# A change to a kernel

A Trainium2 kernel in raw Bass. Each change is traced through the code before it is run; then its result is given, and at the end why.

## The inputs

From the reference program:

~~~python
D_MODEL = 1024
BATCH = 1
SEQ = 1024
DEPTH = 2
GRID_W = 64
CTX_LEN = 256
HEAD_DIM = 64
ATT_WIDTH = D_MODEL // 2
ATT_HEADS = ATT_WIDTH // HEAD_DIM
LRU_WIDTH = D_MODEL // 2
LRU_BLOCKS = 8
LRU_BLOCK = LRU_WIDTH // LRU_BLOCKS
LRU_CONV = 4
LRU_PAD = (2, 1)
LRU_C = 8.0
IN_WIDTH_EVEN = 3 * ATT_WIDTH + 2 * LRU_WIDTH
WIN_ROWS_MAX = 8
WIN_COLS = 16
Q_ROWS = 2
SC_WIDTH = D_MODEL
SC_CONV = 3
SC_PAD = (1, 1)
FFN_HIDDEN = ((8 * D_MODEL + 3 * 256 - 1) // (3 * 256)) * 256
N_EVEN = (DEPTH + 1) // 2
N_ODD = DEPTH // 2
EPS = 1e-6
kernel_name = "hybrid_na_rglru_shortconv_dit"
_drawn_inputs = setup_inputs
def setup_inputs(seed: int = 0) -> dict:
    key = jax.random.key(seed)
    ks = iter(jax.random.split(key, 32))
    D = D_MODEL
    f32 = jnp.float32
    def nrm(shape, s):
        return s * jax.random.normal(next(ks), shape, f32)
    u = jax.random.uniform(next(ks), (N_EVEN, 2, LRU_WIDTH), f32, minval=0.9, maxval=0.999)
    p = u ** (1.0 / LRU_C)
    lam = jnp.log(p) - jnp.log1p(-p)
    return {
        "x": nrm((BATCH, SEQ, D), 1.0),
        "c": nrm((BATCH, D), 1.0),
        "ctx": nrm((BATCH, CTX_LEN, D), 1.0),
        "c_ctx": nrm((D,), 1.0),
        "mod_w": nrm((DEPTH, D, 6 * D), D ** -0.5),
        "mod_b": nrm((DEPTH, 6 * D), 0.02),
        "norm1_g": 1.0 + nrm((DEPTH, D), 0.05),
        "norm2_g": 1.0 + nrm((DEPTH, D), 0.05),
        "ffn_w_gu": nrm((DEPTH, D, 2 * FFN_HIDDEN), D ** -0.5),
        "ffn_w_down": nrm((DEPTH, FFN_HIDDEN, D), FFN_HIDDEN ** -0.5),
        "e_w_in": nrm((N_EVEN, D, IN_WIDTH_EVEN), D ** -0.5),
        "e_w_out": nrm((N_EVEN, ATT_WIDTH + LRU_WIDTH, D), (ATT_WIDTH + LRU_WIDTH) ** -0.5),
        "e_conv_w": nrm((N_EVEN, LRU_CONV, LRU_WIDTH), LRU_CONV ** -0.5),
        "e_conv_b": nrm((N_EVEN, LRU_WIDTH), 0.02),
        "e_lru_wr": nrm((N_EVEN, 2, LRU_BLOCKS, LRU_BLOCK, LRU_BLOCK), LRU_BLOCK ** -0.5),
        "e_lru_br": nrm((N_EVEN, 2, LRU_WIDTH), 0.02),
        "e_lru_wi": nrm((N_EVEN, 2, LRU_BLOCKS, LRU_BLOCK, LRU_BLOCK), LRU_BLOCK ** -0.5),
        "e_lru_bi": nrm((N_EVEN, 2, LRU_WIDTH), 0.02),
        "e_lru_lam": lam,
        "e_rpb": nrm((N_EVEN, ATT_HEADS, 2 * WIN_ROWS_MAX - 1, 2 * WIN_COLS - 1), 0.1),
        "o_w_in": nrm((N_ODD, D, 3 * SC_WIDTH), D ** -0.5),
        "o_conv_w": nrm((N_ODD, SC_CONV, SC_WIDTH), SC_CONV ** -0.5),
        "o_w_out": nrm((N_ODD, SC_WIDTH, D), SC_WIDTH ** -0.5),
        "final_g": 1.0 + nrm((D,), 0.05),
    }
def setup_inputs(seed=0):
    import zlib
    import numpy as np
    out = dict(_drawn_inputs(seed))
    spreads = {}
    factors = {'norm2_g': 2.744, 'e_lru_br': 8.0, 'e_lru_bi': 8.0, 'e_rpb': 8.0}
    for name, (base, spread) in spreads.items():
        noise = np.random.default_rng([zlib.crc32(name.encode()), seed]).standard_normal(out[name].shape)
        drawn = base * np.exp(spread * noise) if base else spread * noise
        out[name] = jnp.asarray(drawn.astype(out[name].dtype))
    for name, factor in factors.items():
        out[name] = (out[name] * factor).astype(out[name].dtype)
    return out
~~~

## The kernel

This version passes the check below. Parts that the changes do not touch are left out, as marked.

~~~python
from contextlib import ExitStack
import concourse.bass as bass
from concourse import mybir
ALU = mybir.AluOpType
ACT = mybir.ActivationFunctionType
AX_X = mybir.AxisListType.X
F32 = mybir.dt.float32
F32R = mybir.dt.float32r
P = 128
EPS = 1e-6
FAR = 1e30
GRID = 64
# ... lines 13 to 16 left out
        self.eng, self.sem, self.n, self.base = eng, sem, 0, 0
# ... lines 18 to 26 left out
def backbone(nc, t):
    x, context, out = t["x"], t["ctx"], t["out"]
    _, SEQ, D = x.shape
    CTX = context.shape[1]
    FT = D // P
    TT = SEQ // P
    CT = CTX // P
    KEYS = CTX + SEQ
    LT = t["e_conv_b"].shape[1] // P
    HID = t["ffn_w_down"].shape[1]
    ROUNDS = HID // (2 * P)
    _, HEADS, NR, NC = t["e_rpb"].shape
    MODS = 6
    SH1, SC1, G1, SH2, SC2, G2 = range(MODS)
    assert (SEQ, D, CTX, LT, HEADS, NR, NC) == (2 * HALF, 1024, 256, 4, 8, 15, 31)
    es = ExitStack()
    with es:
        def sem(name):
            return es.enter_context(nc.semaphore(name))
        def keep(name, shape, dt=F32):
            return es.enter_context(nc.sbuf_tensor(name, shape, dt))
        def at(kb, name, shape, dt=F32):
            with ExitStack() as s:
                if kb:
                    s.enter_context(nc.sbuf_tensor("below_" + name, [P, int(kb * 256)], F32))
                return s.enter_context(nc.sbuf_tensor(name, shape, dt))
        h_spill = nc.dram_tensor("h_spill", (P, FT, SEQ), F32, kind="Internal").ap()
# ... lines 54 to 66 stand in the diff
        low_all = at(92.25, "low_all", [P, HEADS * TT])
        sums = at(92.5, "sums", [P, HEADS * TT])
        inv = at(92.75, "inv", [P, HEADS * TT])
        inv_rows = at(93, "inv_rows", [P, HALF])
        x_rms = at(0, "x_rms", [P, FT, SEQ])
        act_hi = keep("act_hi", [P, FT, SEQ], F32R)
        mod_ring = at(0, "mod_ring", [P, 8, UNIT])
        act_lo = keep("act_lo", [P, FT, SEQ], F32R)
        w_hi4 = keep("w_hi4", [P, 4, UNIT], F32R)
        w_lo4 = keep("w_lo4", [P, 4, UNIT], F32R)
        raw = keep("raw", [P, 2, UNIT])
        ident = keep("ident", [P, P])
        ones = keep("ones", [P, P])
        mod_bias = keep("mod_bias", [P, 2 * MODS, FT])
        mods = keep("mods", [P, 2 * MODS, FT])
        mods_ctx = keep("mods_ctx", [P, 2, FT])
        par = keep("par", [P, 124])
        cond = keep("cond", [P, FT, 2])
        gains = keep("gains", [P, 5, FT])
# ... lines 86 to 98 left out
        h = at(0, "h", [P, FT, SEQ])
# ... lines 100 to 112 left out
        far_rows = at(96, "far_rows", [P, HEADS * NR * GRID * GRID // (4 * P)])
        rpb_neg = at(99.75, "rpb_neg", [HEADS * NR, NC])
        hid_hi = at(64, "hid_hi", [P, 2, SEQ], F32R)
        hid_lo = at(72, "hid_lo", [P, 2, SEQ], F32R)
        silu_g = at(80, "silu_g", [P, 2, HALF])
        hid_f = at(84, "hid_f", [P, 2, HALF])
        mod_in_f = at(88, "mod_in_f", [P, 2, UNIT])
        mod_acc_f = at(60, "mod_acc_f", [P, UNIT])
        z_hi = at(64, "z_hi", [P, 2, SEQ], F32R)
        z_lo = at(72, "z_lo", [P, 2, SEQ], F32R)
        cg_sb = at(80, "cg_sb", [P, 2, HALF])
        conv_t = [at(84, "conv_t0", [P, SEQ]), at(96.25, "conv_t1", [P, SEQ])]
        z_f = at(88, "z_f", [P, 2, HALF])
        t_pad = at(92, "t_pad", [P, SEQ + 2])
        gain_row = at(96.25, "gain_row", [P, D])
        fin_rows = [at(kb, f"fin_rows{j}", [P, D]) for j, kb in enumerate((88, 92, 52, 56))]
        lru_r = at(0, "lru_r", [P, 2, KEYS])
        lru_i = at(10, "lru_i", [P, 2, KEYS])
        lru_q = at(20, "lru_q", [P, 2, KEYS])
        gate_w = at(30, "gate_w", [P, 4, P])
# ... lines 133 to 138 stand in the diff
        xc_lo = at(68, "xc_lo", [P, KEYS + 6], F32R)
        xc_hi = at(25, "xc_hi", [P, KEYS], F32R)
        gate_hi = at(96, "gate_hi", [P, 4, P], F32R)
        gate_lo = at(66, "gate_lo", [P, 4, P], F32R)
        x_conv = at(73.5, "x_conv", [P, KEYS])
        ctx_hi = at(80, "ctx_hi", [P, FT, CTX], F32R)
        ctx_lo = at(88, "ctx_lo", [P, FT, CTX], F32R)
        EDGE = 14 * GRID
        MID = 10 * GRID
        MID0 = EDGE + CTX
        WIDE = MID + CTX
        assert WIDE == 896 and WIDE <= UNIT
        q_st = at(0, "q_st", [P, 2, SEQ], F32R)
        k_hi = at(8, "k_hi", [P, 2, KEYS], F32R)
        k_lo = at(18, "k_lo", [P, 2, KEYS], F32R)
        probs = [at(28 + 3.5 * j, f"probs{j}", [P, WIDE]) for j in range(3)]
        pt_hi = [pt_hi0, at(38.5, "pt_hi1", [P, 4, 7, P], F32R)]
        pt_lo = [pt_lo0, at(52.5, "pt_lo1", [P, 4, 7, P], F32R)]
        bias_t = at(66.5, "bias_t", [P, 2, MID0 + MID])
        v_st = [at(80.5, "v_even", [P, 2, TT + CT, P], F32R), at(90.5, "v_odd", [P, 2, TT + CT, P], F32R)]
        k_raw0 = at(85.5, "k_raw0", [P, KEYS])
        q_raw0 = at(95.5, "q_raw0", [P, SEQ])
# ... lines 161 to 177 left out
        s_x = [sem(f"x_landed{j}") for j in range(TT + CT)]
        s_xp, s_xsq, s_xstd, s_xinv = sem("x_placed"), sem("x_squared"), sem("x_rms_ready"), sem("x_inverse_ready")
        s_xm, s_xma = sem("x_modulated_by_dve"), sem("x_modulated_by_act")
        s_mod = [sem(f"mod_landed{j}") for j in range(8)]
        s_modmm, s_modrow, s_modt, s_modset = sem("mod_summed"), sem("mod_row_by_act"), sem("mod_turned"), sem("mod_set")
        s_modrow_d = sem("mod_row_by_dve")
        s_mu = (sem("mod_unit_landed0"), sem("mod_unit_landed1"))
        s_mp = [sem(f"mod_part_landed{j}") for j in range(4)]
        s_macc, s_mfin, s_mset = sem("mod_unit_added"), sem("mod_totals_ready"), sem("mod_vector_set")
        s_const = sem("constants_ready")
        s_raw = (sem("raw_landed0"), sem("raw_landed1"))
        s_hi, s_split = sem("unit_hi"), sem("unit_split")
        s_sq, s_sum, s_ss, s_sqrt, s_rstd = sem("squared"), sem("summed"), sem("sumsq_in_psum"), sem("rms_ready"), sem("diag_ready")
        s_bc, s_scal, s_nhi, s_norm = sem("rstd_spread"), sem("scaled_ready"), sem("normed_hi"), sem("norm_done")
        s_spill, s_reload = sem("h_spilled"), [sem(f"h_reloaded{j}") for j in range(3)]
        s_proj, s_projev = sem("proj_done"), sem("proj_evacuated")
        s_qk = sem("qk_stored")
        s_pad, s_conv = sem("pads_zero"), sem("x_convolved")
        s_gw, s_gwz = sem("gate_w_landed"), sem("gate_w_zero")
# ... lines 197 to 206 stand in the diff
        s_preset = sem("bias_preset")
        s_bstep = sem("pool_step")
        s_vst, s_vraw, s_vp = [sem(f"v_stored{j}") for j in range(5)], sem("v_landed"), sem("v_split")
        s_hraw, s_hd, s_hstep = sem("qk_landed"), sem("qk_split"), sem("qk_hi")
        s_sc, s_min, s_exp = sem("scores_done"), sem("min_ready"), sem("probs_ready")
        s_inv, s_spread, s_invr = sem("inverse_sums_ready"), sem("inverse_spread"), sem("inverse_rows_ready")
        s_pt = sem("probs_turned")
        s_pth, s_ptl = sem("turned_hi"), sem("turned_lo")
        s_pv, s_moved, s_fold = sem("pv_done"), sem("y_low_part_moved"), sem("y_folded")
        s_yf, s_yh, s_yl = sem("y_scaled"), sem("y_hi"), sem("y_lo")
        s_out, s_hup = sem("out_done"), sem("h_updated")
        s_gu, s_silu, s_hidf = sem("gate_up_done"), sem("silu_ready"), sem("hidden_ready")
        s_hidh, s_hid = sem("hidden_hi"), sem("hidden_split")
        s_sg, s_cg, s_t = sem("short_done"), sem("cg_ready"), sem("t_ready")
        s_zf, s_zh, s_z = sem("z_ready"), sem("z_hi_ready"), sem("z_split")
        s_tz, s_grow = sem("t_pads_zero"), sem("gain_row_landed")
        s_fturn, s_fsq, s_fstd = sem("fin_turned"), sem("fin_squared"), sem("fin_rms_ready")
        s_fta, s_fpart = sem("fin_first_half_turned"), sem("fin_first_half_squared")
        s_fscale, s_fin = sem("fin_scale_ready"), sem("fin_row_ready")
# ... lines 226 to 228 left out
        def alone(eng):
            eng.sem_inc(s_alone, 1)
# ... lines 231 to 243 left out
        def window(b):
            lo = [min(max(r - 4, 0), SEQ // GRID - 8) for r in (2 * b, 2 * b + 1)]
# ... lines 246 to 248 left out
        STEPS = TT * HEADS
        BLOCKS = STEPS // 4
# ... lines 251 to 303 left out
        def _(sp):
# ... lines 305 to 360 left out
            inner = bass.AP(tensor=rpb_wide.tensor, offset=8 * GRID, ap=[[GRID * GRID, HEADS * NR], [GRID + 1, GRID - 15], [1, 16]])
            sp.dma_start(inner, rpb_neg[:, 7:23].rearrange("p (a k) -> p a k", a=1).to_broadcast([HEADS * NR, GRID - 15, 16])).then_inc(s_wide, 16)
# ... lines 363 to 399 left out
                    for k in range(4):
                        load_mod_p(LT - 1, k)
            for k in range(4, FT):
                load_mod_p(LT - 1, k)
            def load_bias(head):
                for a in range(2):
                    for lo, r, n in ((0, 1 - a, 14), (MID0 + a * GRID, 3, 8)):
                        sp.dma_start(bias_t[64 * a:64 * a + 64, head % 2, lo:lo + n * GRID].rearrange("p (j c) -> p j c", c=GRID),
                                     rpb_wide[head, r:r + n].rearrange("j c k -> c j k")).then_inc(s_bias[head % 2], 16)
            def load_head(head):
                pair, hh = divmod(head, 2)
                k_to, q_to = (k_raw0, q_raw0) if head < 2 else (k_raw, q_raw)
                for a in range(2):
                    half = slice(64 * a, 64 * a + 64)
                    sp.dma_start(k_to[half, :], k_spill[pair, 64 * hh:64 * hh + 64, :]).then_inc(s_hraw, 16)
                    sp.dma_start(q_to[half, :], q_spill[pair, 64 * hh:64 * hh + 64, :]).then_inc(s_hraw, 16)
            def load_values(pair):
                sp.dma_start(v_raw[:], v_spill[:, :, pair * P:(pair + 1) * P]).then_inc(s_vraw, 16)
            for j in range(2):
# ... lines 419 to 425 stand in the diff
            sp.wait_ge(s_hd, 1)
            load_head(1)
            for j in range(5):
                sp.wait_ge(s_vst[j], 16 * V_TILES // 5)
# ... lines 430 to 437 stand in the diff
                    load_values(head // 2)
                sp.wait_ge(s_hd, head)
# ... lines 440 to 445 stand in the diff
            sp.wait_ge(s_pt, STEPS)
            sp.dma_start(h[:, 6:8, :], h_spill[:, 6:8, :]).then_inc(s_reload[2], 16)
            for j in range(2, 2 * FT):
                load_unit(U_O + j, j % 2, column_unit(w_out, (j % FT) * P))
            def ffn_loads(layer, u0, i, mod=None):
                gu, down = t["ffn_w_gu"][layer], t["ffn_w_down"][layer]
                for j, off in enumerate((0, HID, P, HID + P)):
                    load_unit(6 * i + (u0 + j), j % 2, column_unit(gu, i * (2 * P) + off))
                    if mod is not None:
                        for k in (2 * j, 2 * j + 1):
                            load_mod(mod_in_f, 1, mod, mod + LT, k)
                for j in range(2):
                    load_unit(6 * i + (u0 + 4 + j), j % 2, down[bass.ds(i * (2 * P) + j * P, P), :])
            ffn_loads(0, U_F0, 0)
            with sp.Fori(1, 1 + MODS) as i:
                ffn_loads(0, U_F0, i, i - 1)
            with sp.Fori(1 + MODS, ROUNDS) as i:
                ffn_loads(0, U_F0, i)
            with sp.Fori(0, FT // 2) as i:
# ... lines 465 to 467 left out
                    load_unit(8 * i + (U_S + 6 + j), j % 2, t["o_w_out"][0][bass.ds(i * (2 * P) + j * P, P), :])
            with sp.Fori(0, ROUNDS) as i:
                ffn_loads(1, U_F1, i)
            sp.wait_ge(s_zf, 2 + 2 * FT)
            sp.dma_start(gain_row[:], bass.AP(tensor=t["final_g"].tensor, offset=0, ap=[[0, P], [1, D]])).then_inc(s_grow, 16)
            for tt in range(TT):
                sp.wait_ge(s_fin, tt + 1)
                sp.dma_start(out[0, tt * P:(tt + 1) * P, :], fin_rows[tt % 4][:]).then_inc(s_store[tt % 4], 16)
            for j in range(4):
                sp.wait_ge(s_store[j], 16 * TT // 4)
        @block.gpsimd
        def _(pool):
            steps = Steps(pool, s_bstep)
            steps.run(nc.gpsimd.memset(ident[:], 0.0))
            nc.gpsimd.affine_select(out=ident[:], in_=ident[:], compare_op=ALU.not_equal, fill=1.0, base=0,
                                    pattern=[[-1, P]], channel_multiplier=1).then_inc(s_ident, 1)
            nc.gpsimd.memset(zero[:], 0.0)
            nc.gpsimd.memset(eps_t[:], EPS).then_inc(s_ident, 1)
            nc.gpsimd.memset(ones[:], 1.0).then_inc(s_ident, 1)
# ... lines 487 to 493 stand in the diff
                pool.wait_ge(s_raw[parity], 8 * u + (16 - 8 * parity))
                if free is not None:
                    pool.wait_ge(*free)
                nc.gpsimd.tensor_tensor(w_hi, raw[:, parity, :], ones[:, 0:1].to_broadcast([P, UNIT]),
                                        ALU.mult).then_inc(s_hi, 1)
                pool.wait_ge(s_hi, u + 1)
# ... lines 500 to 508 stand in the diff
            pool.wait_ge(s_norm, 8 * (N_CTX + 1))
            nc.gpsimd.memset(gate_w[:], 0.0).then_inc(s_gwz, 1)
            for lo, w in ((0, 2), (CTX + 2, 3), (KEYS + 5, 1)):
                nc.gpsimd.memset(x_pad[:, lo:lo + w], 0.0).then_inc(s_pad, 1)
# ... lines 513 to 523 stand in the diff
                pool.wait_ge(s_v, CT)
                steps.run(nc.gpsimd.memset(bias_t[:, :, EDGE:MID0], 0.0))
                steps.run(nc.gpsimd.memset(bias_t[:, :, MID0 + 9 * GRID:MID0 + 10 * GRID], FAR))
                steps.run(nc.gpsimd.memset(bias_t[0:64, :, MID0 + 8 * GRID:MID0 + 9 * GRID], FAR))
                nc.gpsimd.memset(bias_t[64:P, :, MID0:MID0 + GRID], FAR).then_inc(s_preset, 1)
                pool.wait_ge(s_preset, 1)
            def high(dst, src, n):
                return nc.gpsimd.tensor_tensor(dst, src, ones[:, 0:1].to_broadcast([P, n]), ALU.mult)
            def split_head(head, part):
# ... lines 533 to 538 stand in the diff
                    high(k_hi[:, slot, :], k_from[:], KEYS).then_inc(s_hstep, 1)
                    high(q_st[:, slot, :], q_from[:], SEQ).then_inc(s_hstep, 1)
                    pool.wait_ge(s_hstep, 3 * head + 2)
                    return
                nc.gpsimd.tensor_tensor(k_lo[:, slot, :], k_from[:], k_hi[:, slot, :], ALU.subtract).then_inc(s_hstep, 1)
                pool.wait_ge(s_hstep, 3 * head + 3)
                nc.gpsimd.tensor_tensor(q_st[64:P, slot, :], q_from[64:P, :], q_st[64:P, slot, :], ALU.subtract).then_inc(s_hd, 1)
                pool.wait_ge(s_hd, head + 1)
            def split_values(pair):
                slot = pair % 2
                pool.wait_ge(s_vraw, 16 * (pair + 1))
                if pair >= 2:
                    pool.wait_ge(s_pv, 4 * (pair - 1))
                own = (slice(0, 64), slice(64, P))
                for hh in range(2):
                    steps.run(nc.gpsimd.tensor_tensor(v_st[hh][:, slot, :, own[hh]], v_raw[:, :, own[hh]],
                                                      ones[:, 0:64].rearrange("p (a c) -> p a c", a=1).to_broadcast([P, V_TILES, 64]), ALU.mult))
                for hh in range(2):
                    nc.gpsimd.tensor_tensor(v_st[hh][:, slot, :, own[1 - hh]], v_raw[:, :, own[hh]],
                                            v_st[hh][:, slot, :, own[hh]], ALU.subtract).then_inc(s_vp, 1)
                pool.wait_ge(s_vp, 2 * (pair + 1))
            def y_scaled(g):
                pool.wait_ge(s_fold, g + 1)
                pool.wait_ge(s_invr, g + 1)
                y = y_f[block_of(g)]
                nc.gpsimd.tensor_tensor(y, y, inv_rows[block_of(g)[0], :], ALU.mult).then_inc(s_yf, 1)
                pool.wait_ge(s_yf, g + 1)
            def y_low(g):
# ... lines 567 to 576 stand in the diff
                if j < 6:
                    pool.wait_ge(*((s_pv, 3 * BLOCKS // 4), (s_min, STEPS - TT), (s_pv, BLOCKS - 1), (s_yf, BLOCKS),
                                   (s_pv, BLOCKS - 1), used_o(1))[j])
                else:
                    pool.wait_ge(*used_o(j - 4))
                nc.gpsimd.tensor_tensor(w_hi, raw[:, j % 2, :], ones[:, 0:1].to_broadcast([P, UNIT]),
                                        ALU.mult).then_inc(s_hi, 1)
                pool.wait_ge(s_hi, U_O + j + 1)
                if j != 1:
                    out_weight_low(j)
            def out_weight_low(j):
                w_hi, w_lo = out_slot(j)
                if j == 1:
                    pool.wait_ge(s_pv, BLOCKS - 1)
                nc.gpsimd.tensor_tensor(w_lo, raw[:, j % 2, :], w_hi, ALU.subtract).then_inc(s_split, 1)
                pool.wait_ge(s_split, U_O + j + 1)
            preset_bias()
            for part in range(2):
                split_head(0, part)
            for part in range(2):
                split_head(1, part)
            split_values(0)
            for head in range(2, HEADS):
                y_scaled(2 * head - 4)
                split_head(head, 0)
                split_head(head, 1)
                y_low(2 * head - 4)
                y_scaled(2 * head - 3)
                if head % 2 == 0:
# ... lines 606 to 618 stand in the diff
            y_low(BLOCKS - 2)
            out_weight_low(1)
            y_scaled(BLOCKS - 1)
            y_low(BLOCKS - 1)
            for j in range(2, 2 * FT):
                out_weight(j)
            for j in range(6):
                split(U_F0 + j, j, j % 2, used_o(12 + j) if j < 4 else None)
            with pool.Fori(1, ROUNDS) as i:
                for j in range(6):
                    split(6 * i + (U_F0 + j), j, j % 2, used_f(0, i - 1, j))
            for j in range(8):
                split(U_S + j, j % 4, j % 2, used_f(0, ROUNDS - 1, j) if j < 4 else used_s(0, j - 4))
            with pool.Fori(1, SHORT_LAST) as i:
                for j in range(8):
                    split(8 * i + (U_S + j), j % 4, j % 2, used_s(i - 1, j + 4) if j < 4 else used_s(i, j - 4))
            for j in range(8):
                free = used_s(SHORT_LAST - 1, j + 4) if j < 4 else used_s(SHORT_LAST, j - 4) if j < 6 else used_f(0, ROUNDS - 1, j - 2)
                split(8 * SHORT_LAST + U_S + j, j % 4 if j < 6 else j - 2, j % 2, free)
# ... lines 638 to 644 left out
        def _(pe):
# ... lines 646 to 660 left out
            def norm_sum(n):
                pe.wait_ge(s_sum, 8 * (n - N_F0 + 1))
                for j in range(NORMS[n][2] // P):
                    mm = pe.matmul(bank[:, 7, j:j + 1], sumsq[:, j * P:(j + 1) * P], ones[:, 0:1], start=True, stop=True)
                mm.then_inc(s_ss, 1)
            def norm_spread(n):
                pe.wait_ge(s_rstd, n - N_F0 + 2)
                for j in range(NORMS[n][2] // P):
                    mm = pe.matmul(bank[:, SPREAD[n], j * P:(j + 1) * P], ones[:, :], diag[:, j, :], start=True, stop=True)
                mm.then_inc(s_bc, 1)
            def mod_totals(n, acc):
                pe.wait_ge(s_macc, 8 * n + 10)
                for m in range(FT):
                    mm = pe.matmul(bank[:, 7, m:m + 1], acc[:, m * P:(m + 1) * P], ones[:, 0:1], start=True, stop=True)
# ... lines 675 to 732 left out
            pe.sem_inc(s_mfin, 1)
# ... lines 734 to 740 left out
            def x_spread(n):
                for j in range(NORMS[n][2] // P):
                    mm = pe.matmul(bank[:, SPREAD[n], j * P:(j + 1) * P], ones[:, :], x_diag[:, 4 * n + j, :], start=True, stop=True)
# ... lines 744 to 783 left out
            def project_in(i):
                for g, (unit, part) in enumerate(GROUPS):
# ... lines 786 to 790 left out
                    else:
                        mm = columns(bank[:, g % 5, :], unit, act_hi, act_lo, slice(part * HALF, (part + 1) * HALF), part)
# ... lines 793 to 810 left out
            for n, tt in enumerate(V_ORDER):
                if n >= 4:
                    pe.wait_ge(s_vev, n - 3)
                a_hi, a_lo, c0 = (act_hi, act_lo, tt * P) if tt < TT else (ctx_hi, ctx_lo, (tt - TT) * P)
# ... lines 815 to 826 left out
            def scores(s):
                hd, b = divmod(s, TT)
                k0, wide = window(b)
                if b == 0:
                    pe.wait_ge(s_hd, hd + 1)
# ... lines 832 to 853 left out
            def inverse_spread(g):
# ... lines 855 to 857 left out
                for j in range(4):
                    mm = pe.transpose(bank[:, 7, j * P:(j + 1) * P], inv[:, 4 * g + j:4 * g + j + 1].to_broadcast([P, P]), ident[:])
# ... lines 860 to 875 left out
            def project_out(half, m, dst, ks=None):
                unit = half * FT + m
                w_hi, w_lo = out_slot(unit)
                pe.wait_ge(s_split, U_O + unit + 1)
                sl = slice(half * HALF, (half + 1) * HALF)
                order = (*range(LT, FT), *range(LT))
                for k in order if ks is None else ks:
                    if unit < 2 and k == 0:
                        pe.wait_ge(s_yl, BLOCKS)
                    w = (w_hi[:, k * P:(k + 1) * P], w_lo[:, k * P:(k + 1) * P])
                    mm = product(dst, w, act_hi[:, k, sl], act_lo[:, k, sl], k == LT, k == LT - 1)
                return mm
            for j in range(-2, STEPS + 5):
                if 0 <= j < STEPS:
                    turn_probs(j)
                if j >= 5 and j % 4 == 1:
                    inverse_spread((j - 5) // 4)
                if j >= 6 and j % 4 != 1:
                    values((j - 6) // 4, (j - 6) % 4)
# ... lines 895 to 901 stand in the diff
            def out_group(half, m, dst):
                early = half == 0 and m < 2
                return project_out(half, m, bank[:, m, :] if early else dst, range(LT) if early else None)
            out_groups(0, out_group, N_F0)
            def gate_up(layer, i, u0, norm_in, q, at_k=None, then=None, banks=None):
                q0 = 4 * ROUNDS * layer
                half, tile = divmod(q, 2)
                if banks is None:
                    pe.wait_ge(s_hidf, 4 * i + (q0 + q + 1))
                    banks = (2 * tile, 2 * tile + 1)
                for a in range(2):
                    if half == 0:
                        pe.wait_ge(s_split, 6 * i + (u0 + 2 * tile + a + 1))
                    columns(bank[:, banks[a], :], 2 * tile + a, act_hi, act_lo,
                            slice(half * HALF, (half + 1) * HALF), norm_in + half,
                            at_k[a] if at_k is not None else None).then_inc(s_gu, 1)
                    if then is not None and a == 0:
                        then()
            def first_norm(n):
# ... lines 921 to 977 left out
            def short_group(i, tile, unit, half, b, free, at_k=None):
# ... lines 979 to 981 left out
                columns(bank[:, b, :], (3 * tile + unit) % 4, act_hi, act_lo, slice(half * HALF, (half + 1) * HALF),
# ... lines 983 to 1060 left out
        def _(act):
# ... lines 1062 to 1072 left out
            def modulate(n, f):
                _, half, w, gain, shift, which = NORMS[n]
                act.wait_ge(s_scal, 8 * (n - N_F0) + f + 1)
                dst = act_hi[:, f, cols(n)]
# ... lines 1077 to 1130 left out
            act.sem_inc(s_projev, 5)
            act.sem_inc(s_gatev, 3)
            act.sem_inc(s_qk, 16)
# ... lines 1134 to 1156 left out
            for c in range(2):
                act.wait_ge(s_modmm, FT * (c + 1))
                for a in range(2 - c):
                    nc.scalar.copy(mod_row[:, c, a * HALF:(a + 1) * HALF], bank[0:2, 4 + 2 * c + a, :]).then_inc(s_modrow, 1)
# ... lines 1161 to 1163 left out
            for n in (0, 1, 2):
                src, _, w, gain, shift, which = NORMS[n]
                for f in range(FT):
# ... lines 1167 to 1180 left out
                    nc.scalar.copy(act_hi[:, f, cols(n)], scaled[:, k % 3, 0:w]).then_inc(s_nhi, 1)
            act.wait_ge(s_norm, 8 * (N_CTX + 1))
            act.wait_ge(s_const, 3)
            for i in range(LT):
# ... lines 1185 to 1187 left out
                for g, (unit, part) in enumerate(GROUPS[:8]):
                    out_of(g)
                    w = CTX if part == 2 else HALF
                    if unit == 0:
                        dst = 2 if part == 2 else CTX + 5 + part * HALF
                        nc.scalar.copy(x_pad[:, dst:dst + w], bank[:, g % 5, 0:w]).then_inc(s_projev, 1)
                        continue
                    if g == 1:
                        act.wait_ge(s_qk, 80 * i + 16)
                    o = 2 * (unit - 1) + part
                    nc.scalar.activation(qk_out[:, o, 0:w], bank[:, g % 5, 0:w], ACT.Copy,
                                         scale=-(64 ** -0.5) if unit == 1 else 1.0).then_inc(s_projev, 1)
                    act.wait_ge(s_projev, 10 * i + (5 + g + 1))
                    at0 = 0 if part == 2 else (CTX if unit == 2 else 0) + part * HALF
                    dst = (q_spill if unit == 1 else k_spill)[i, :, at0:at0 + w]
                    act.dma_start(dst, qk_out[:, o, 0:w]).then_inc(s_qk, 16)
                if i == 0:
                    act.wait_ge(s_spill, 16)
                if i == 0:
                    act.wait_ge(s_filled, 64)
                act.wait_ge(s_gw, i * 128 + 128)
                nc.scalar.copy(gate_hi[:], gate_w[:]).then_inc(s_gwh, 1)
# ... lines 1210 to 1215 stand in the diff
                                         ACT.Gelu_apprx_tanh).then_inc(s_projev, 1)
                for g in range(12):
                    m, (lo, w, _) = g // 3, GATE_CHUNKS[g % 3]
                    of = i + (m % 2 * 8 + m // 2 * LT)
                    act.wait_ge(s_gate, 12 * i + g + 1)
# ... lines 1221 to 1227 stand in the diff
                for d in range(2):
                    sp = sp4[:, i + d * LT:i + d * LT + 1]
                    nc.scalar.activation(lru_r[:, d, :], lru_r[:, d, :], ACT.Exp, bias=sp, scale=sp).then_inc(s_s, 1)
                act.wait_ge(s_s, 4 * i + 4)
                for d in range(2):
                    nc.scalar.activation(lru_q[:, d, :], lru_q[:, d, :], ACT.Sqrt).then_inc(s_rs, 1)
            act.wait_ge(s_qk, 16 + 80 * LT)
            for n, tt in enumerate(V_ORDER):
                act.wait_ge(s_v, n + 1)
                if n >= 5:
                    act.wait_ge(s_vst[n % 5], 16 * (n // 5))
                nc.scalar.copy(v_tok[:, n % 5, :], bank[:, n % 4, :]).then_inc(s_vev, 1)
                act.wait_ge(s_vev, n + 1)
                act.dma_start(v_spill[:, tt, :], v_tok[:, n % 5, :]).then_inc(s_vst[n % 5], 16)
            def exps(s):
                w = width(s) + CTX
                act.wait_ge(s_min, s + 1)
                nc.scalar.activation(probs[s % 3][:, 0:w], probs[s % 3][:, 0:w], ACT.Exp, bias=low_all[:, s:s + 1], scale=-1.0,
                                     accum_out=sums[:, s:s + 1]).then_inc(s_exp, 1)
            def turned_high(s):
                g, i = divmod(s, 4)
                n = 7 if window(s % TT)[1] else 6
                if s == 4:
                    for j in range(5):
                        act.wait_ge(s_vst[j], 16 * V_TILES // 5)
                if i == 0 and g >= 2:
                    act.wait_ge(s_pv, g - 1)
                act.wait_ge(s_pt, s + 1)
                o = (2 + 2 * (s % 2)) * HALF
                nc.scalar.copy(pt_hi[g % 2][:, i, 0:n, :], bank_f[:, o:o + n * P].rearrange("p (c n) -> p c n", n=P)).then_inc(s_pth, 1)
            def inverse_rows(g):
                rows = block_of(g)[0]
                act.wait_ge(s_spread, g + 1)
                if g:
                    act.wait_ge(s_yf, g)
                nc.scalar.copy(inv_rows[rows, :], bank[rows, 7, :]).then_inc(s_invr, 1)
            def y_high(g):
                act.wait_ge(s_yf, g + 1)
                nc.scalar.copy(act_hi[block_of(g)], y_f[block_of(g)]).then_inc(s_yh, 1)
# ... lines 1267 to 1282 stand in the diff
                    low_part_moved(j // 4 - 2)
                if j >= 6 and j % 4 == 2 and j < STEPS + 6:
                    inverse_rows((j - 6) // 4)
                if j >= 11 and j % 4 == 3:
                    y_high((j - 11) // 4)
            act.wait_ge(s_const, 4)
            norm_pair(N_F0, 0)
            def silu(layer, i, q):
                q0 = 4 * ROUNDS * layer
                act.wait_ge(s_gu, 8 * i + (2 * q0 + 2 * q + 1))
                act.wait_ge(s_hidf, 4 * i + (q0 + q + 1))
                b = {2: 7, 3: 4}[q] if isinstance(i, int) and i == 0 and q >= 2 else 2 * (q % 2)
                nc.scalar.activation(silu_g[:, q % 2, :], bank[:, b, :], ACT.Silu).then_inc(s_silu, 1)
            def hidden_high(layer, i, q):
                half, tile = divmod(q, 2)
                act.wait_ge(s_hidf, 4 * i + (4 * ROUNDS * layer + q + 3))
                from_ = bank[:, 3, :] if isinstance(i, int) and i == ROUNDS - 1 and q == 3 else hid_f[:, tile, :]
                nc.scalar.copy(hid_hi[:, tile, half * HALF:(half + 1) * HALF], from_).then_inc(s_hidh, 1)
            def ffn_round(layer, i, qs=range(4)):
# ... lines 1302 to 1312 left out
            def cg_copy(i, tile, half, b):
                act.wait_ge(s_sg, 12 * i + short_at(i, tile, 0, half))
                nc.scalar.copy(cg_sb[:, half, :], bank[:, b, :]).then_inc(s_cg, 1)
            def z_high(i, tile, half):
                act.wait_ge(s_zf, 4 * i + z_at(i, tile, half) + 3)
                from_ = bank[:, tile, :] if isinstance(i, int) and i == SHORT_LAST and half else z_f[:, half, :]
                nc.scalar.copy(z_hi[:, tile, half * HALF:(half + 1) * HALF], from_).then_inc(s_zh, 1)
# ... lines 1320 to 1354 left out
        def _(dve):
# ... lines 1356 to 1383 left out
            def low(n, f):
                _, _, w, _, shift, which = NORMS[n]
                dve.wait_ge(s_nhi, 8 * n + f + 1)
                V.scalar_tensor_tensor(out=act_lo[:, f, cols(n)], in0=bank[:, SCALED[n] + f % 2, 0:w], scalar=shift[:, which, f:f + 1],
                                       in1=act_hi[:, f, cols(n)], op0=ALU.add, op1=ALU.subtract).then_inc(s_norm, 1)
# ... lines 1389 to 1483 left out
            for s, credits in ((s_conv, 1), (s_lru, 1), (s_macc, 2), (s_hup, 2),
                               (s_hidf, 2), (s_zf, 2)):
                dve.sem_inc(s, credits)
# ... lines 1487 to 1525 left out
            def first_low(k):
                n, f = divmod(k, FT)
                a_hi, a_lo = (ctx_hi, ctx_lo) if n == N_CTX else (act_hi, act_lo)
                w = NORMS[n][2]
                dve.wait_ge(s_nhi, k + 1)
                if n == N_CTX:
                    V.scalar_tensor_tensor(out=ctx_lo[:, f, :], in0=scaled[:, k % 3, 0:w], scalar=NORMS[n][4][:, NORMS[n][5], f:f + 1],
                                           in1=ctx_hi[:, f, :], op0=ALU.add, op1=ALU.subtract).then_inc(s_norm, 1)
                else:
                    V.tensor_tensor(a_lo[:, f, cols(n)], scaled[:, k % 3, 0:w], a_hi[:, f, cols(n)], ALU.subtract).then_inc(s_norm, 1)
# ... lines 1536 to 1560 left out
            def convolve(i):
# ... lines 1562 to 1564 left out
                for j in range(4):
                    c = i + (PAR["conv_w"] + j * LT)
                    w, b = par[:, c:c + 1], par[:, i + PAR["conv_b"]:i + PAR["conv_b"] + 1]
                    for part, (src, dst, n) in enumerate(((0, 0, CTX), (CTX + 3, CTX, SEQ))):
# ... lines 1569 to 1585 left out
            def recur(i):
# ... lines 1587 to 1593 left out
                for d in range(2):
                    R, I, Q = lru_r[:, d, :], lru_i[:, d, :], lru_q[:, d, :]
# ... lines 1596 to 1604 left out
                steps.run(V.tensor_tensor(lru_i[:, 0, 0:SEQ], lru_q[:, 0, CTX:], lru_q[:, 1, CTX:], ALU.add))
                dve.wait_ge(s_projev, 10 * i + 15)
                V.scalar_tensor_tensor(out=lru_q[:, 0, 0:SEQ], in0=lru_i[:, 0, 0:SEQ], scalar=0.5, in1=g_gelu[:],
                                       op0=ALU.mult, op1=ALU.mult).then_inc(s_lru, 1)
                for k in range(4, FT):
                    mod_part(i, k)
            def gate_low(i):
                dve.wait_ge(s_gwh, i + 1)
                V.tensor_tensor(gate_lo[:], gate_w[:], gate_hi[:], ALU.subtract).then_inc(s_gwl, 1)
                dve.wait_ge(s_xch, i + 1)
                V.tensor_tensor(xc_lo[:, 2:2 + CTX], x_conv[:, 0:CTX], xc_hi[:, 0:CTX], ALU.subtract)
                V.tensor_tensor(xc_lo[:, CTX + 5:CTX + 5 + SEQ], x_conv[:, CTX:], xc_hi[:, CTX:], ALU.subtract).then_inc(s_xcl, 1)
# ... lines 1617 to 1629 left out
            def logits(s):
# ... lines 1631 to 1644 left out
                else:
                    far = low_ctx[:, s:s + 1]
                    steps.run(V.tensor_tensor_reduce(out=probs[s % 3][:, w:w + CTX], in0=bank_f[:, w:w + CTX],
                                                     in1=zero[:, 0:1].to_broadcast([P, CTX]), scale=1.0, scalar=FAR, op0=ALU.add,
# ... lines 1649 to 1655 left out
            def turned_low(s):
# ... lines 1657 to 1660 left out
                V.tensor_tensor(pt_lo[g % 2][:, i, 0:n, :], bank_f[:, o:o + n * P].rearrange("p (c n) -> p c n", n=P),
                                pt_hi[g % 2][:, i, 0:n, :], ALU.subtract).then_inc(s_ptl, 1)
# ... lines 1663 to 1666 left out
            for j in range(-2, STEPS + 5):
                if j + 2 < STEPS:
                    logits(j + 2)
                if j >= 3 and j % 4 == 3 and j < STEPS:
                    inverse_sums(j // 4)
                if 0 <= j < STEPS:
# ... lines 1673 to 1691 left out
            def hidden_low(layer, i, q):
# ... lines 1693 to 1696 left out
                V.tensor_tensor(hid_lo[:, tile, sl], hidden_from(i, q), hid_hi[:, tile, sl], ALU.subtract).then_inc(s_hid, 1)
# ... lines 1698 to 1730 left out
            for lo in (0, SEQ + 1):
# ... lines 1732 to 1739 left out
            def short_conv(i, tile):
                dve.wait_ge(s_t, 4 * i + 2 * tile + 2)
                for j in range(3):
                    w = par[:, bass.ds(2 * i + (PAR["short_w"] + j * FT + tile), 1)]
                    if j == 0:
                        steps.run(V.tensor_scalar(conv_t[tile][:], t_pad[:, 0:SEQ], w, None, ALU.mult))
                    else:
                        steps.run(V.scalar_tensor_tensor(out=conv_t[tile][:], in0=t_pad[:, j:j + SEQ], scalar=w, in1=conv_t[tile][:],
# ... lines 1748 to 1754 left out
            def z_low(i, tile, half, b):
                dve.wait_ge(s_zh, 4 * i + z_at(i, tile, half) + 1)
                sl = slice(half * HALF, (half + 1) * HALF)
                V.tensor_tensor(z_lo[:, tile, sl], z_from(i, half, b), z_hi[:, tile, sl], ALU.subtract).then_inc(s_z, 1)
# ... lines 1759 to 1802 left out
def kernel(**inputs):
# ... lines 1804 to 1808 left out
    for name in INPUTS:
        a = np.ascontiguousarray(inputs[name])
        arrays["in_" + name] = a
        tensors[name] = nc.dram_tensor("in_" + name, a.shape, F32, kind="ExternalInput").ap()
    tensors["out"] = nc.dram_tensor("out", inputs["x"].shape, F32, kind="ExternalOutput").ap()
# ... lines 1814 to 1816 left out
~~~

## The check

Each version is built for the chip and then run in the instruction-level simulator with its race detector on. The run must end, and the outputs must be finite and agree with the reference within bounds. A version can fail by a data race, a semaphore race, a deadlock, NaN or inf, wrong values, a read of memory that it has not written, or a refusal by the build. The simulator fills memory that was never written with NaN and refuses most reads of bytes that still belong to an earlier tile. The race detector takes semaphore waits and drains, with what follows from them, as order. Queue order serves between TensorE's matmuls and transposes, except in the row-tile case below; on another engine it does not order a compute instruction's write after an earlier compute instruction's read, whatever the distance. It also counts as data races, when nothing orders them, two engines on one PSUM bank and 32-partition quadrant, reads included; two matmuls from different row tiles of one tiling mode into one bank and quadrant; and two Pool instructions in which different Q7 cores both read or both write the same 16 partitions, the cores being counted from each operand's start partition. A wait on an engine's compute instruction covers its earlier compute instructions. Most reads of SBUF or PSUM bytes last written under another tensor's name are refused, padding included.

## Change 1, to the kernel above

~~~diff
--- before.py
+++ after.py
@@ -54,13 +54,13 @@
         q_spill = nc.dram_tensor("q_spill", (LT, P, SEQ), F32, kind="Internal").ap()
         k_spill = nc.dram_tensor("k_spill", (LT, P, KEYS), F32, kind="Internal").ap()
         v_spill = nc.dram_tensor("v_spill", (P, TT + CT, LT * P), F32, kind="Internal").ap()
-        r_spill = nc.dram_tensor("r_spill", (LT, P, SEQ), F32, kind="Internal").ap()
+        rh_spill = nc.dram_tensor("rh_spill", (LT, P, SEQ), F32, kind="Internal").ap()
+        rl_spill = nc.dram_tensor("rl_spill", (LT, P, SEQ), F32, kind="Internal").ap()
         rpb_wide = nc.dram_tensor("rpb_wide", (HEADS, NR, GRID, GRID), F32, kind="Internal").ap()
         k_raw = at(16, "k_raw", [P, KEYS])
         q_raw = at(21, "q_raw", [P, SEQ])
         v_raw = at(25, "v_raw", [P, TT + CT, P])
         y_f = at(32, "y_f", [P, LT, SEQ])
-        r_f = at(48, "r_f", [P, LT, SEQ])
         pt_hi0 = at(64, "pt_hi0", [P, 4, 7, P], F32R)
         pt_lo0 = at(78, "pt_lo0", [P, 4, 7, P], F32R)
         low_ctx = at(92, "low_ctx", [P, HEADS * TT])
@@ -133,6 +133,8 @@
         mod_in_p = [at(kb, f"mod_in_p{j}", [P, UNIT]) for j, kb in enumerate((32, 36, 58, 62))]
         mod_acc_p = at(44, "mod_acc_p", [P, UNIT])
         g_gelu = at(40, "g_gelu", [P, SEQ])
+        lru_hi = at(40, "lru_hi", [P, SEQ], F32R)
+        lru_lo = at(20, "lru_lo", [P, SEQ], F32R)
         qk_out = at(48, "qk_out", [P, 5, HALF])
         v_tok = at(48, "v_tok", [P, 5, LT * P])
         x_pad = at(68, "x_pad", [P, KEYS + 6])
@@ -197,10 +199,9 @@
         s_gate, s_gatev = sem("gate_done"), sem("gate_evacuated")
         s_gwh, s_gwl, s_xch, s_xcl = sem("gate_w_hi"), sem("gate_w_lo"), sem("x_conv_hi"), sem("x_conv_lo")
         s_s, s_rs, s_lru = sem("decay_ready"), sem("root_ready"), sem("lru_done")
-        s_rfree = sem("lru_result_free")
         s_rst, s_rin = sem("lru_stored"), sem("lru_reloaded")
         s_v, s_vev = sem("v_done"), sem("v_evacuated")
-        s_ylh, s_yll = sem("lru_hi"), sem("lru_lo")
+        s_rhi, s_rlo = sem("lru_hi"), sem("lru_lo")
         s_rpb, s_neg = sem("rpb_landed"), sem("rpb_negated")
         s_far, s_filled, s_wide = sem("far_rows_ready"), sem("bias_filled"), sem("bias_widened")
         s_bias = (sem("bias_landed0"), sem("bias_landed1"))
@@ -419,7 +420,7 @@
                 load_unit(U_O + j, j % 2, column_unit(w_out, j * P))
             sp.wait_ge(s_wide, 16 * 16)
             sp.wait_ge(s_qk, 16 + 80 * LT)
-            sp.wait_ge(s_rfree, 1 + LT)
+            sp.wait_ge(s_lru, 1 + LT)
             sp.wait_ge(s_v, CT)
             load_head(0)
             load_bias(0)
@@ -430,8 +431,9 @@
             sp.wait_ge(s_v, V_TILES)
             load_values(0)
             load_bias(1)
+            sp.wait_ge(s_rst, 32 * LT)
             for j in range(LT):
-                sp.dma_start(r_f[:, j, :], r_spill[j]).then_inc(s_rin, 16)
+                sp.dma_start(act_lo[:, LT + j, :].bitcast(F32), rl_spill[j]).then_inc(s_rin, 16)
             for head in range(2, HEADS):
                 if head % 2 == 0:
                     sp.wait_ge(s_vp, 2 * (head // 2))
@@ -440,6 +442,9 @@
                 load_head(head)
                 sp.wait_ge(s_min, 8 * (head - 1))
                 load_bias(head)
+            sp.wait_ge(s_hd, HEADS)
+            for j in range(LT):
+                sp.dma_start(act_hi[:, LT + j, :].bitcast(F32), rh_spill[j]).then_inc(s_rin, 16)
             sp.wait_ge(s_sc, STEPS)
             sp.dma_start(h[:, 0:3, :], h_spill[:, 0:3, :]).then_inc(s_reload[0], 16)
             sp.dma_start(h[:, 3:6, :], h_spill[:, 3:6, :]).then_inc(s_reload[1], 16)
@@ -487,7 +492,6 @@
             nc.gpsimd.memset(far_rows[:], FAR).then_inc(s_far, 1)
             pool.wait_ge(s_rpb, 16)
             nc.gpsimd.tensor_scalar(rpb_neg[:], rpb_neg[:], -1.0, None, ALU.mult).then_inc(s_neg, 1)
-            pool.sem_inc(s_rfree, 1)
             pool.wait_ge(s_ident, 3)
             def split(u, slot, parity, free=None):
                 w_hi, w_lo = w_slot(slot)
@@ -500,9 +504,12 @@
                 nc.gpsimd.tensor_tensor(w_lo, raw[:, parity, :], w_hi, ALU.subtract).then_inc(s_split, 1)
             def store_lru(i):
                 pool.wait_ge(s_lru, i + 2)
-                nc.gpsimd.dma_start(r_spill[i], lru_q[:, 0, 0:SEQ]).then_inc(s_rst, 16)
-                pool.wait_ge(s_rst, 16 * (i + 1))
-                pool.sem_inc(s_rfree, 1)
+                nc.gpsimd.tensor_tensor(lru_hi[:], lru_q[:, 0, 0:SEQ], ones[:, 0:1].to_broadcast([P, SEQ]), ALU.mult).then_inc(s_rhi, 1)
+                pool.wait_ge(s_rhi, i + 1)
+                nc.gpsimd.tensor_tensor(lru_lo[:], lru_q[:, 0, 0:SEQ], lru_hi[:], ALU.subtract).then_inc(s_rlo, 1)
+                pool.wait_ge(s_rlo, i + 1)
+                nc.gpsimd.dma_start(rh_spill[i], lru_hi[:].bitcast(F32)).then_inc(s_rst, 16)
+                nc.gpsimd.dma_start(rl_spill[i], lru_lo[:].bitcast(F32)).then_inc(s_rst, 16)
             for j in range(4):
                 split(j, j, j % 2)
             pool.wait_ge(s_spill, 16)
@@ -513,11 +520,11 @@
             for i in range(1, LT):
                 for j in range(4):
                     split(4 * i + j, j, j % 2, used_p(i - 1, j))
-                    if j == 1 and i >= 2:
+                    if j == 0 and i >= 2:
                         store_lru(i - 2)
             for j in range(4):
                 split(U_V + j, j, j % 2, used_p(LT - 1, j))
-                if j == 1:
+                if j == 0:
                     store_lru(LT - 2)
             store_lru(LT - 1)
             def preset_bias():
@@ -533,6 +540,8 @@
                 slot = head % 2
                 k_from, q_from = (k_raw0, q_raw0) if head < 2 else (k_raw, q_raw)
                 if part == 0:
+                    if head == 0:
+                        pool.wait_ge(s_rst, 32 * LT)
                     pool.wait_ge(s_hraw, 64 * (head + 1))
                     if head >= 2:
                         pool.wait_ge(s_sc, 8 * (head - 1))
@@ -567,10 +576,6 @@
                 pool.wait_ge(s_yh, g + 1)
                 nc.gpsimd.tensor_tensor(act_lo[block_of(g)], y_f[block_of(g)], act_hi[block_of(g)], ALU.subtract).then_inc(s_yl, 1)
                 pool.wait_ge(s_yl, g + 1)
-            def lru_low(j):
-                pool.wait_ge(s_ylh, j + 1)
-                nc.gpsimd.tensor_tensor(act_lo[:, LT + j, :], r_f[:, j, :], act_hi[:, LT + j, :], ALU.subtract).then_inc(s_yll, 1)
-                pool.wait_ge(s_yll, j + 1)
             def out_weight(j):
                 w_hi, w_lo = out_slot(j)
                 pool.wait_ge(s_raw[j % 2], 8 * (U_O + j) + (16 - 8 * (j % 2)))
@@ -606,13 +611,9 @@
                     split_values(head // 2)
                 y_low(2 * head - 3)
             out_weight(0)
-            lru_low(0)
             y_scaled(BLOCKS - 4)
-            lru_low(1)
             y_low(BLOCKS - 4)
-            lru_low(2)
             y_scaled(BLOCKS - 3)
-            lru_low(3)
             y_low(BLOCKS - 3)
             out_weight(1)
             y_scaled(BLOCKS - 2)
@@ -895,7 +896,7 @@
                 if j + 2 < STEPS:
                     scores(j + 2)
                 if j == STEPS:
-                    pe.wait_ge(s_yll, LT)
+                    pe.wait_ge(s_rin, 32 * LT)
                     pe.wait_ge(s_min, STEPS)
                     project_out(0, 0, bank[:, 0, :], range(LT, FT))
             project_out(0, 1, bank[:, 1, :], range(LT, FT))
@@ -1210,6 +1211,7 @@
                 act.wait_ge(s_conv, i + 2)
                 nc.scalar.copy(xc_hi[:], x_conv[:]).then_inc(s_xch, 1)
                 act.wait_ge(s_lru, i + 1)
+                act.wait_ge(s_rst, 32 * i)
                 for g in (8, 9):
                     out_of(g)
                     nc.scalar.activation(g_gelu[:, (g - 8) * HALF:(g - 7) * HALF], bank[:, g % 5, :],
@@ -1221,7 +1223,6 @@
                     nc.scalar.activation((lru_i if m % 2 else lru_r)[:, m // 2, lo:lo + w], bank[:, 5 + g % 3, 0:w], ACT.Tanh,
                                          bias=half_b[:, of:of + 1], scale=0.5).then_inc(s_gatev, 1)
                 act.wait_ge(s_gatev, 12 * i + 15)
-                act.wait_ge(s_rfree, i + 1)
                 for d in range(2):
                     sp = sp2[:, i + d * LT:i + d * LT + 1]
                     nc.scalar.activation(lru_q[:, d, :], lru_r[:, d, :], ACT.Tanh, bias=sp, scale=sp).then_inc(s_s, 1)
@@ -1267,16 +1268,9 @@
             def low_part_moved(g):
                 act.wait_ge(s_pv, g + 1)
                 nc.scalar.copy(y_f[block_of(g)], bank[block_of(g + 2)[0], 6, :]).then_inc(s_moved, 1)
-            def lru_high(j):
-                if j == 0:
-                    act.wait_ge(s_rin, 16 * LT)
-                    act.wait_ge(s_hd, HEADS)
-                nc.scalar.copy(act_hi[:, LT + j, :], r_f[:, j, :]).then_inc(s_ylh, 1)
             for j in range(-1, STEPS + 8):
                 if j + 1 < STEPS:
                     exps(j + 1)
-                if STEPS - 10 <= j < STEPS - 6:
-                    lru_high(j - STEPS + 10)
                 if 0 <= j < STEPS:
                     turned_high(j)
                 if j >= 8 and j % 4 == 0 and j < STEPS + 8:
~~~

### Trace

1. The diff, in order.
 - `r_spill` becomes `rh_spill` and `rl_spill` in DRAM; `r_f` goes.
 - `lru_hi` [P, SEQ] at 40 and `lru_lo` at 20 are added as F32R overlays.
 - `s_rfree` goes; `s_ylh, s_yll` become `s_rhi, s_rlo`.
 - sp: `s_rfree` wait becomes `s_lru, 1 + LT`; `rl_spill` loads go to `act_lo[:, LT + j]` and `rh_spill` loads to `act_hi[:, LT + j]`.
 - pool: `store_lru` splits first and issues two DMAs; it is called after `j == 0`; `split_head(0, 0)` waits `s_rst, 32 * LT`; `lru_low` goes.
 - PE: `s_yll, LT` becomes `s_rin, 32 * LT`.
 - act: `s_rst, 32 * i` is added before `g_gelu`; the `s_rfree` wait and `lru_high` go.

2. Placement. `KEYS` = 1280, so `lru_q[:, 0, :]` is 20 to 25 KiB and slot 1 is 25 to 30. `lru_lo` is 20 to 24, exactly the bytes of `lru_q[:, 0, 0:SEQ]`. `lru_hi` is 40 to 44, exactly `g_gelu`. `gate_w` (30 to 32), `mod_in_p` (32 and 36) and `mod_acc_p` (44) stay clear. No new top is reached, so no space question arises.

3. Does `lru_hi` overwrite `g_gelu` while DVE still reads it? The last reader is the `scalar_tensor_tensor` with `in1=g_gelu[:]`, which increments `s_lru`. The credit is 1, so recurrence i brings it to i + 2, and `store_lru(i)` waits `s_lru, i + 2`. The order holds, and the same wait makes `lru_q` readable under its own name.

4. The subtraction reads `lru_q[:, 0, 0:SEQ]` and writes `lru_lo` at the same addresses, element for element and on the same partitions. It reads `lru_hi` after `pool.wait_ge(s_rhi, i + 1)`. The Trainium skill's GPSIMD engine page says consecutive Pool instructions are no barrier between cores; here semaphore waits stand between producer, subtraction and DMA (`s_rlo, i + 1`). Both operands are in SBUF, legal for Pool.

5. Are the overlays refilled too early? Stores 0..i-1 give 32·i. For i = 0 the act wait is 0, for i = 1 it is 32, for i = 3 it is 96. It precedes both gelu writes and the Tanh into `lru_q[:, d, :]`. Store i cannot be issued until recurrence i, which needs that Tanh, so no later DMA can fill the count: exactly 32·i increments exist then. The DMA skill page warns that two DMAs sharing one semaphore can satisfy an intermediate count; each wait here asks for the full total of everything issued, so the warning is met. The next write of `lru_hi` follows `s_lru`, hence act, hence `s_rst`.

6. Names after the overlay. Act rewrites both halves of `g_gelu` and all `KEYS` of both `lru_q` slots before DVE reads them. Nothing reads `lru_lo` bytes as `lru_q` in between.

7. Does the earlier act wait form a cycle? For i = 1 act needs `store_lru(0)`, issued in the pool loop at i = 2 after `split(8, ...)`, which needs `used_p(1, 0)`. Unit 0 is one of the units in `GROUPS[:8]`: the gelu pair is g = 8, 9, and act has evacuated all eight earlier groups by then. Raw half 0 for unit 8 needs split 6, which needs `used_p(0, 2)`, one projection back. For i = 3, `store_lru(2)` follows `split(U_V + 0)`, needing `used_p(3, 0)`. The former j == 1 placement needed `used_p(i, 1)`; the new one needs less. The bodies of `used_p` and part of the sp loads are left out, so this rests on `used_p(i, 0)` counting unit 0's groups. The printed lines show no cycle.

8. sp's `s_rfree` wait is replaced by `s_lru, 1 + LT`. What did the old wait cover? `load_head(0)` fills `k_raw0` at 85.5 and `q_raw0` at 95.5; `load_bias(0)` writes slot 0 of `bias_t`, within 66.5 to 73.5. The final recurrence follows the last gate matmuls and x convolution, and `s_v, CT` is kept. None of these touches 20 to 24 or 40 to 44. Pool's write to 8 to 28 through `k_hi`/`k_lo` is in `split_head`, after its own `s_rst, 128`.

9. Tensors declared before the kept ones need a second look: `k_raw`, `q_raw`, `v_raw` and `y_f` are placed before `act_hi` and `act_lo`. If the allocator stacks, they start from the bottom: `k_raw` 16 to 21, `q_raw` 21 to 25, `v_raw` 25 to 30 lie inside `act_hi[:, 4:8]` (16 to 32), and `y_f` 32 to 48 in `act_lo[:, 0:4]`. The removed `r_f` was 48 to 64, exactly `act_lo[:, 4:8]`.

10. Low part. It lands in `act_lo[:, 4:8]` after `s_v, V_TILES`, when the last V projection has read `act_lo`. `y_f` and `pt_hi0` at 64 are clear of it. `rl_spill` is read after `s_rst, 128`, so both DRAM stores have landed.

11. High part. Could it land on live `k_raw` or `v_raw`? `s_hd` reaches 8 only after pool's last subtraction of head 7 from `q_raw`, with `k_raw` read before. `split_values(3)` runs at head 6 and waits `s_vp, 8` before head 7, so `v_raw` is also finished. sp waits `s_hd, HEADS`. Act's `y_high` writes only the `block_of` part, k below LT. It closes.

12. PE. `s_rin` receives 2·4·16 = 128 = 32·LT, the whole total, before `project_out(0, 0, ..., range(LT, FT))`. Bank reuse still has `s_min, STEPS`, and weights have `s_split`. sp's chain to the high load needs `s_hd` 8, `s_min` 48 and earlier, none of which depends on PE at j = STEPS.

13. Values and dtypes. Rounding into F32R happens in the Pool writes, then bit copies through F32 views preserve it. The Trainium skill's DMA page says a float32r destination always casts and a cast is SWDGE-only; `.bitcast(F32)` on both sides makes these plain copies, legal from sp. Whether the builder objects to an F32R matmul operand written through an F32 view, the Trainium skill does not say. hi plus lo has the same arithmetic as before.

14. Removed `lru_high` and `lru_low` took their `s_rin`, `s_hd`, `s_ylh` and `s_yll` waits. Act's later `y_f` write follows `s_pv`, which follows `s_hd`, which follows pool's `s_rst` wait, so even a `lru_hi` DMA is ordered before it.

15. Weighing. No fault is shown. The riskiest access is the reuse of `g_gelu` and `lru_q` bytes as store sources, closed by `act.wait_ge(s_rst, 32 * i)`; next is the load into `act_hi`, closed by `sp.wait_ge(s_hd, HEADS)`. The remaining risk is the unprinted `used_p` count and the builder's view of the bitcast loads. The forecast is a pass.

Verdict before the run: it passes the check (chance of passing: 80 in 100).

### Result

The version passed the check. It also gave the right result on a Trainium2 chip.

## Why change 1 passed

A near version read memory that it had not written, or went out of bounds:

~~~text
RuntimeError: Attempt to read data for sbuf tensor lru_hi_f (id: 151) accessed memory that's potentially conflicting with
  - lru_hi (line 52, 
~~~

From that version to this one:

~~~diff
--- before.py
+++ after.py
@@ -62,6 +62,4 @@
         v_raw = at(25, "v_raw", [P, TT + CT, P])
         y_f = at(32, "y_f", [P, LT, SEQ])
-        r_hi_f = at(16, "r_hi_f", [P, LT, SEQ])
-        r_lo_f = at(48, "r_lo_f", [P, LT, SEQ])
         pt_hi0 = at(64, "pt_hi0", [P, 4, 7, P], F32R)
         pt_lo0 = at(78, "pt_lo0", [P, 4, 7, P], F32R)
@@ -138,5 +136,4 @@
         lru_hi = at(40, "lru_hi", [P, SEQ], F32R)
         lru_lo = at(20, "lru_lo", [P, SEQ], F32R)
-        lru_hi_f, lru_lo_f = at(40, "lru_hi_f", [P, SEQ]), at(20, "lru_lo_f", [P, SEQ])
         qk_out = at(48, "qk_out", [P, 5, HALF])
         v_tok = at(48, "v_tok", [P, 5, LT * P])
@@ -437,5 +434,5 @@
             sp.wait_ge(s_rst, 32 * LT)
             for j in range(LT):
-                sp.dma_start(r_lo_f[:, j, :], rl_spill[j]).then_inc(s_rin, 16)
+                sp.dma_start(act_lo[:, LT + j, :].bitcast(F32), rl_spill[j]).then_inc(s_rin, 16)
             for head in range(2, HEADS):
                 if head % 2 == 0:
@@ -448,5 +445,5 @@
             sp.wait_ge(s_hd, HEADS)
             for j in range(LT):
-                sp.dma_start(r_hi_f[:, j, :], rh_spill[j]).then_inc(s_rin, 16)
+                sp.dma_start(act_hi[:, LT + j, :].bitcast(F32), rh_spill[j]).then_inc(s_rin, 16)
             sp.wait_ge(s_sc, STEPS)
             sp.dma_start(h[:, 0:3, :], h_spill[:, 0:3, :]).then_inc(s_reload[0], 16)
@@ -512,6 +509,6 @@
                 nc.gpsimd.tensor_tensor(lru_lo[:], lru_q[:, 0, 0:SEQ], lru_hi[:], ALU.subtract).then_inc(s_rlo, 1)
                 pool.wait_ge(s_rlo, i + 1)
-                nc.gpsimd.dma_start(rh_spill[i], lru_hi_f[:]).then_inc(s_rst, 16)
-                nc.gpsimd.dma_start(rl_spill[i], lru_lo_f[:]).then_inc(s_rst, 16)
+                nc.gpsimd.dma_start(rh_spill[i], lru_hi[:].bitcast(F32)).then_inc(s_rst, 16)
+                nc.gpsimd.dma_start(rl_spill[i], lru_lo[:].bitcast(F32)).then_inc(s_rst, 16)
             for j in range(4):
                 split(j, j, j % 2)
~~~

The riskiest place is the new DRAM store in `store_lru`. Pool writes the rounded row as `lru_hi`, an F32R tensor. The DMA must send those bytes as F32. The DMA skill page says a cast is done only on the GpSimd path, that a float32r source is read as float32, and that a float32r destination always casts. So the loads from sp into `act_lo` and `act_hi` need an F32 view to be plain copies; by that page the store's F32R source would not cast even without one. The store uses an F32 view all the same. `nc.gpsimd.dma_start(rh_spill[i], lru_hi[:].bitcast(F32))` gives one that still carries the name `lru_hi`.

The near version used a second tensor, `lru_hi_f`, at the same 40 KiB. The message refuses exactly that read: `lru_hi_f` conflicts with `lru_hi`. The deciding rule is the check's own: most reads of bytes last written under another tensor's name are refused.

By the same rule, `lru_lo_f` would likely be refused next. So would PE's read of `act_lo` and `act_hi` after loads named `r_lo_f` and `r_hi_f` (both not run). The bitcast views of `act_lo[:, LT + j, :]` and `act_hi[:, LT + j, :]` keep the name there too.

Reuse of the bytes is ordered separately. `act.wait_ge(s_rst, 32 * i)` asks for every increment issued so far before `g_gelu` and `lru_q` are rewritten. `sp.wait_ge(s_hd, HEADS)` keeps the high load off live `k_raw`, `q_raw` and `v_raw`. `pe.wait_ge(s_rin, 32 * LT)` asks for all 128 before the first product.

The trace in hindsight. The forecast was right. Steps 5, 11 and 12 decided the ordering, and their counts hold: 32·i stored before trip i, `s_hd` 8, `s_rin` 2·4·16 = 128.



Step 13 treated the bitcasts as a matter of dtype and casting. It did not say that they also keep the writer's name, which is what the near version's message turns on. Steps 6 and 9 checked names and bytes but not this point.

Step 7 rested on the left-out `used_p` and on unprinted loads; the passing run shows no deadlock there. Step 13's open doubt, whether the builder takes F32R operands loaded through an F32 view, is settled by the pass for these loads from the Internal tensors `rl_spill` and `rh_spill`, and the chip run gave the right result.

To carry over. When a store or load must treat F32R bytes as F32, check that it uses a `.bitcast` view of the tensor that was written or will be read, not a second tensor placed at the same address. Then check that each rewrite of a DMA's source is ordered after the DMA has read it; here `act.wait_ge(s_rst, 32 * i)` waits for the full count issued so far.
